# A change to a kernel

A Trainium2 kernel in raw Bass. Each change is traced through the code before it is run; then its result is given, and at the end why.

## The inputs

From the reference program:

~~~python
D_MODEL = 1024
BATCH = 1
SEQ = 512
DEPTH = 2
N_MIXERS = 2
S5_GROUP = 16
S5_GROUPS = D_MODEL // S5_GROUP
S5_STATE = 64
N_HEADS = 16
HEAD_DIM = D_MODEL // N_HEADS
IDX_HEADS = 8
IDX_DIM = 64
TOPK_MAX = 256
Q_BLOCK = 128
ROPE_THETA = 10000.0
D_FF = ((8 * D_MODEL // 3 + 255) // 256) * 256
N_S5 = (DEPTH + 1) // 2
N_DSA = DEPTH // 2
DSA_PROJ = 3 * D_MODEL + IDX_HEADS * IDX_DIM + IDX_DIM + IDX_HEADS
EPS = 1e-6
DEPTH_2 = 1
HEAD_DIM_2 = 64
MEM_LEN = 256
NORM_EPS = 1e-6
NEG = -1e30
SCALE = HEAD_DIM_2 ** -0.5
A_HEADS = 4
A_CONFIGS = ((128, 1), (512, 4), (2048, 16))
B_HEADS = 4
SB_BLOCK = 128
C_HEADS = 4
C_KV_HEADS = 2
C_WINDOW = 128
D_HEADS = 4
MOBA_BLOCK = 256
MOBA_TOPK = 3
MOBA_QCHUNK = 16
BAND_BLOCK = 128
REL_BUCKETS = 32
REL_MAX_DIST = 2048
A_BIAS_LO = 0
C_BIAS_LO = A_HEADS
D_BIAS_LO = A_HEADS + C_HEADS
REL_HEADS = A_HEADS + C_HEADS + D_HEADS
X_HEADS = 4
X_HEAD_DIM = 64
X_W = X_HEADS * X_HEAD_DIM
X_SCALE = X_HEAD_DIM ** -0.5
def setup_inputs(seed=0):
    out = dict(first_inputs(seed))
    for name, value in second_inputs(seed + 1).items():
        if name != "x":
            out[name + "_2"] = value
    return out
def setup_inputs(seed=0):
    import zlib
    import numpy as np
    out = dict(_drawn_inputs(seed))
    spreads = {}
    factors = {'s5_lambda_re': 8.0,
     'dsa_q_norm': 8.0,
     'dsa_k_norm': 8.0,
     'g_mix_2': 3.471,
     'g_group_2': 4.552,
     'sinks_2': 8.0,
     'g_cross_2': 8.0,
     'g_mem_2': 8.0,
     'g_mlp_2': 4.118,
     'g_final_2': 2.745}
    for name, (base, spread) in spreads.items():
        noise = np.random.default_rng([zlib.crc32(name.encode()), seed]).standard_normal(out[name].shape)
        drawn = base * np.exp(spread * noise) if base else spread * noise
        out[name] = jnp.asarray(drawn.astype(out[name].dtype))
    for name, factor in factors.items():
        out[name] = (out[name] * factor).astype(out[name].dtype)
    return out
~~~

## The kernel

This version passes the check below. Parts that the changes do not touch are left out, as marked.

~~~python
# ... lines 1 to 3 stand in the diff
from concourse import mybir
F32 = mybir.dt.float32
F32R = mybir.dt.float32r
I32 = mybir.dt.int32
ALU = mybir.AluOpType
ACT = mybir.ActivationFunctionType
AX = mybir.AxisListType
P = 128
S = 512
D = 1024
TB = S // P
KT = D // P
EPS = 1e-6
NEG = -1e30
BIG = 2.0 ** 100
G, GH, GP = 64, 16, 64
CH = P // GH
NC = S // CH
GB = P // GH
NB = G // GB
TABS = 4
SEEDED = [0 < b < NB - 1 for b in range(NB)]
CQ = CH // 2
TURN_BANKS, U_EARLY = [5, 1, 6, 0, 2, 0, 7, 6], 5
HD = 64
NH = 16
# ... lines 30 to 38 left out
MEM = 256
NREL = 12
# ... lines 41 to 46 stand in the diff
    row, col = np.arange(P)[:, None], np.arange(P)[None, :]
    masks = np.stack([np.where(col <= row, 0, -NEG), col >= row, col < row], 1).astype(f)
# ... lines 49 to 77 left out
FFN_RUN, FFN_DN = 8, 3
# ... lines 79 to 83 left out
HOUT_SLOT = 125
# ... lines 85 to 90 left out
GLU_PANEL, DSA_PANEL, WO_PANEL, VAB_PANEL = 0, 4, 12, 14
VCD_PANEL, HOUT_PANEL, XO_PANEL, PANELS = 15, 16, 18, 20
FFN_CHUNK, MLP_CHUNK = [0, 3], 6
X_SOFT = 6 * KT
# ... lines 95 to 100 left out
KV_ORDER = (0, 2, 1, 3)
# ... lines 102 to 123 left out
DN_INTO = {1: (0, 0), 2: (0, 0), 3: (0, 1), 4: (1, 0), 5: (1, 1), 6: (0, 1), 7: (1, 1)}
# ... lines 125 to 132 left out
def program(nc, w, out):
    with ExitStack() as ctx:
        def sem(name):
            return ctx.enter_context(nc.semaphore(name))
        def fixed(name, shape, dt=F32):
            return ctx.enter_context(nc.sbuf_tensor(name, shape, dt))
# ... lines 139 to 146 left out
        ident = fixed("ident", [P, P])
        masks = fixed("masks", [P, 3, P])
        sign = fixed("sign", [P, 2])
        gains = fixed("gains", [P, len(GAINS) * KT])
        half_neg = fixed("half_neg", [P, 16])
        minus_one = fixed("minus_one", [P, 1])
        warm = fixed("warm", [P, 1])
        one = fixed("one", [P, 1])
        quarter = fixed("quarter", [P, 1])
        ones = fixed("ones", [P, P])
# ... lines 157 to 165 stand in the diff
        rope_q = fixed("rope_q", [P, 2, TB, HD])
        rope_k = fixed("rope_k", [P, 2, TB, HD])
        gain_qk = fixed("gain_qk", [P, 2, HD])
        head_ss = fixed("head_ss", [P, 3, 8])
        head_rs = fixed("head_rs", [P, 5, 8])
        q_ss = fixed("q_ss", [P, TB, NH])
# ... lines 172 to 178 stand in the diff
        KB = 1024
        region_at = {n: nc.lookup_mloc(t).addr for n, t in (
            ("arena", arena), ("spare", spare), ("x_hi", xT_hi), ("x_lo", xT_lo), ("w_hi", w_hi), ("w_lo", w_lo), ("raw", raw),
            ("x_res", x_res), ("sum_a", sum_a), ("rope", rope), ("rope_q", rope_q), ("rope_k", rope_k))}
        def place(name, where, at, shape, dt=F32):
            return nc.alloc_sbuf_tensor_at(name, shape, dt, offset=region_at[where] + at)
# ... lines 185 to 258 left out
        qT = place("qT", "arena", 16 * KB, [P, KT, S])
        kT = place("kT", "arena", 32 * KB, [P, KT, S])
        v_dsa = place("v_dsa", "arena", 48 * KB, [P, TB, D])
# ... lines 262 to 270 left out
        BLK = [0, 0, 2 * P, 5 * P]
        score = place("score", "spare", 6 * KB, [P, 9 * P])
        ranked = place("ranked", "arena", 64 * KB, [P, 9 * P])
        chosen = place("chosen", "arena", 64 * KB + 36 * P, [P, 9 * P])
        equal = place("equal", "spare", 2 * KB, [P, 512])
        seen = place("seen", "spare", 4 * KB, [P, 512])
        probs = place("probs", "arena", 0, [P, 8, 512])
        probs_t = place("probs_t", "spare", 0, [P, 4, 512])
# ... lines 279 to 284 left out
        hqk = place("hqk", "arena", 16 * KB, [P, 16, S])
        v_ab = place("v_ab", "arena", 48 * KB, [P, TB, 512])
        v_cd = place("v_cd", "arena", 56 * KB, [P, TB, 384])
        bias = place("bias", "arena", 62 * KB, [P, NREL, S])
# ... lines 289 to 299 left out
        kxT = place("kxT", "rope", 0, [P, 2, MEM])
        vx = place("vx", "rope_q", 0, [P, 2, MEM])
        qxT = place("qxT", "arena", 66 * KB, [P, 2, S])
# ... lines 303 to 312 left out
        turned, x_hi_done, x_lo_done = sem("turned"), sem("x_hi_done"), sem("x_lo_done")
# ... lines 314 to 332 left out
        head_sq_done, head_sin, head_added, head_rstd, head_done, q_rstd, key_scaled = (
            sem("head_sq_done"), sem("head_sin"), sem("head_added"), sem("head_rstd"), sem("head_done"), sem("q_rstd"), sem("key_scaled"))
        head_t, head_t_sb, key_cos = sem("head_t"), sem("head_t_sb"), sem("key_cos")
# ... lines 336 to 341 left out
        col_dot, col_max, col_prob, col_inv, col_norm, col_turn, col_turn_sb, col_pv = (
            sem("col_dot"), sem("col_max"), sem("col_prob"), sem("col_inv"), sem("col_norm"), sem("col_turn"), sem("col_turn_sb"),
            sem("col_pv"))
# ... lines 345 to 349 left out
            sem("mem_scale"), sem("mem_t"), sem("mem_t_sb"), sem("ld_kvw"), sem("kv_done"), sem("kv_sb"), sem("kv_out"), sem("ld_kv"))
        xq_sb = sem("xq_sb")
# ... lines 352 to 396 stand in the diff
        HOUT_GROUPS, HOUT_BANKS = ((0, 2), (1, 3)), (0, 1, 2, 3, 4, 6, 7, 5)
        def hout_last(step):
            return step[1] == 1 and step[3] == 1
        def hout_freed(c):
            return sum(not hout_last(step) for step in HOUT_STEPS[:c + 1])
        FIRST_BANKS, LATE_BANKS, PANEL_BANKS = (2, 3, 4, 5), (6, 7, 2, 3), (0, 1, 2, 3)
# ... lines 403 to 411 left out
        def _(sp):
# ... lines 413 to 423 left out
            sp.dma_start(masks[:, :, :], w["c_masks"]).then_inc(ld_masks, 16)
# ... lines 425 to 427 left out
            sp.dma_start(sinks[:, :], w["sinks_2"][0:1, :].broadcast_to([P, 4])).then_inc(ld_qk, 16)
# ... lines 429 to 441 left out
            def tiles(ap):
# ... lines 443 to 450 left out
            for j in range(4):
                for k in range(0, KT, 4):
# ... lines 453 to 455 left out
                    if g == 0:
                        def table_copy(n):
                            side, gs = n // 2, slice(G // TABS * n, G // TABS * n + G // TABS)
                            of, to = slice(GP * side, GP * side + GP), slice(GP - GP * side, P - GP * side)
                            sp.wait_ge(s5_cos, 2 * n + 2)
                            sp.dma_start(tab_s[to, gs, :], tab_s[of, gs, :]).then_inc(s5_tab[n], 16)
                            sp.dma_start(tab_c[to, gs, :], tab_c[of, gs, :]).then_inc(s5_tab[n], 16)
# ... lines 463 to 541 left out
            sp.dma_start(kxT[:, :, :].rearrange("p m n -> p (m n)"), kv_dram[:, 0, :]).then_inc(ld_kv, 16)
            sp.dma_start(vx[:, :, :].rearrange("p m n -> p (m n)"), kv_dram[:, 1, :]).then_inc(ld_kv, 16)
# ... lines 544 to 586 left out
        def _(pool):
# ... lines 588 to 692 left out
            def head_add(e):
                if e < TB:
                    pool.wait_ge(n_free, bank_freed(DSA_PANEL, e))
# ... lines 696 to 707 left out
            def query_rstd(tb):
                pool.wait_ge(n_free, bank_freed(head_panel("q1"), tb))
                rsqrt(q_ss[:, tb, :], q_ss[:, tb, :], NH, 1.0 / HD).then_inc(q_rstd, 1)
# ... lines 711 to 716 left out
            for name in HEADS[:5]:
# ... lines 718 to 734 left out
                if name == "k1":
                    pool.wait_ge(key_scaled, 2)
# ... lines 737 to 743 stand in the diff
                    pool.tensor_tensor(inv_sum[:, c], row_sum[:, c], minus_one[:, 0:1], ALU.pow).then_inc(col_inv, 1)
            split_run(WO_SLOT, 1)
            invert_columns(dsa_units, DSA_UNIT)
# ... lines 747 to 751 left out
            invert_columns(soft_units, SOFT_UNIT)
# ... lines 753 to 765 left out
        def _(act):
            act.dma_start(ident[:, :], w["c_ident"]).then_inc(ld_const, 16)
# ... lines 768 to 777 left out
            def square(first, last):
                act.wait_ge(ld_x, 16)
                for s in range(first, last):
                    if s >= 1:
                        act.wait_ge(s5_sq, s)
                    act.activation(junk[:, :], xp[:, s, :], ACT.Square, accum_out=ssq[:, s:s + 1]).then_inc(s5_sq, 1)
            act.wait_ge(ld_mem, 16)
            for m in range(2):
                if m:
                    act.wait_ge(mem_sq, 1)
                act.activation(mem_junk[:, :], mem[:, m, :], ACT.Square, accum_out=ssq[:, 32 + m:33 + m]).then_inc(mem_sq, 1)
            act.wait_ge(s5_ang, 1)
            act.activation(small[:, 12, :], small[:, 11, :], ACT.Sin).then_inc(s5_sin, 1)
            act.activation(small[:, 13, :], small[:, 11, :], ACT.Sin, scale=0.5).then_inc(s5_sin, 1)
            act.wait_ge(ld_late, 16)
            act.wait_ge(mem_rstd, 1)
            for m in range(2):
                act.activation(mem_diag[:, m, :], ident[:, :], ACT.Copy, scale=rstd[:, 32 + m:33 + m]).then_inc(mem_scale, 1)
# ... lines 796 to 804 left out
            def rows_scaled(first, last):
                act.wait_ge(s5_rstd, 1)
                for s in range(first, last):
                    of, at = slice(NC * (s // CQ), NC * (s // CQ) + NC), s % CQ
                    act.activation(u[:, :, s, :], xp[of, at, :].rearrange("p (g h) -> p g h", h=GH), ACT.Copy, scale=rstd[of, at:at + 1]).then_inc(s5_u, 1)
# ... lines 810 to 815 left out
            act.activation(pw_is[:, :, :], pw_i[:, :, :], ACT.Copy, scale=sign[:, 1:2]).then_inc(s5_pw_is, 1)
# ... lines 817 to 819 left out
            def table(n):
                side, at = n // 2, G // TABS * (n % 2)
                rows, gs, of = slice(GP * side, GP * side + GP), slice(G // TABS * n, G // TABS * n + G // TABS), slice(at, at + G // TABS)
                act.wait_ge(s5_turns, 1)
                act.activation(tab_s[rows, gs, :], turns[rows, of, :], ACT.Sin, scale=6.283185)
                act.activation(turns[rows, of, :], turns[rows, of, :], ACT.Abs).then_inc(s5_cos, 1)
                act.wait_ge(s5_cos, 2 * n + 1)
                act.activation(tab_c[rows, gs, :], turns[rows, of, :], ACT.Sin, bias=quarter[rows, :], scale=-6.283185).then_inc(s5_cos, 1)
# ... lines 828 to 892 left out
            def turn_hi(j0, n, gain=None, width=S, dst=xT_hi, view=None, banks=4, k0=0, order=range(KT), at=0):
                for n_th in range(k0, n):
# ... lines 895 to 899 left out
                    act.activation(o, i, ACT.Copy, scale=1.0 if gain is None else gains[:, gain * KT + k:gain * KT + k + 1]).then_inc(x_hi_done, 1)
# ... lines 901 to 904 left out
            def row_squares(count, tb, cols, at):
                if count:
                    act.wait_ge(row_sq, count)
                act.activation(sq_junk[:, 0:cols.stop - cols.start], x_res[:, tb, cols], ACT.Square, accum_out=ssq[:, at:at + 1]).then_inc(row_sq, 1)
# ... lines 909 to 915 left out
            def right_row(n, tb):
                act.wait_ge(row_rstd, TB * n + tb + 1)
                act.activation(x_n[:, tb, 512:D], x_res[:, tb, 512:D], ACT.Copy, scale=rstd[:, tb:tb + 1]).then_inc(norm_right, 1)
# ... lines 919 to 924 left out
            def half_hi(j0, gain, banks, i):
                act.wait_ge(turned, turns_until(j0) + i + 1)
                for q in range(2):
                    k, half = 2 * (i % 4) + q, slice(256 * (i // 4), 256 * (i // 4) + 256)
                    ins = act.activation(xT_hi[:, k, half], PS[:, banks[i], 256 * q:256 * q + 256], ACT.Copy,
                                         scale=gains[:, gain * KT + k:gain * KT + k + 1])
# ... lines 931 to 1108 left out
            def index_relu(e):
                n = P * (e // NI + 2)
                act.wait_ge(idx_dot, e + 1)
                act.activation(PS[:, e % 4, 0:n], PS[:, e % 4, 0:n], ACT.Relu, scale=HD ** -0.5).then_inc(idx_relu, 1)
# ... lines 1113 to 1118 left out
            act.wait_ge(n_free, bank_freed(DSA_PANEL, TB - 1))
            act.activation(ki_raw[:, :, :], PS[:, 3, 0:TB * (HD + NI)].rearrange("p (t n) -> p t n", n=HD + NI), ACT.Copy).then_inc(n_free, TB)
            act.wait_ge(n_free, bank_freed(DSA_PANEL + 1, TB - 1))
# ... lines 1122 to 1144 left out
            def values_out(name, first, last):
                c = 512 * int(name[1])
                for tb in range(first, last):
                    panel_wait(head_panel(name), tb, head_slot(name) + 1)
                    act.activation(v_dsa[:, tb, c:c + 512], PS[:, 4 + tb, :], ACT.Copy).then_inc(n_free, 1)
# ... lines 1150 to 1171 left out
            head_turned(3, kT, 0)
            for n in range(TB, 2 * TB - 2):
# ... lines 1174 to 1215 stand in the diff
            values_out("v1", 2, 3)
# ... lines 1217 to 1223 stand in the diff
            norm_halves(2, n_free, TB * (WO_PANEL + 3), 4 * KT, 3, FIRST_BANKS + LATE_BANKS, WO_SLOT + 5)
            ffn_act(1)
            def tiles_out(g, ti, dst, scale=1.0, width=S, pair=None, between=None):
                pair = ti % 2 if pair is None else pair
                act.wait_ge(t_first, tiles_first(ti))
                act.activation(dst[:, 0, :], PS[:, 2 * pair, 0:width], ACT.Copy, scale=scale).then_inc(xq_sb, 1)
                if between is not None:
                    between()
                act.wait_ge(w_used, g + 1)
                act.activation(dst[:, 1, :], PS[:, 2 * pair + 1, 0:width], ACT.Copy, scale=scale).then_inc(t_free, 1)
# ... lines 1234 to 1256 left out
            def stick_copy(t):
# ... lines 1258 to 1261 left out
                act.activation(probs_t[:, t % 4, 0:cols], PS[:, 6, 0:cols], ACT.Copy).then_inc(st_turn_sb, 1)
# ... lines 1263 to 1316 left out
            stick_out(1)
            round_run(VCD_SLOT + 2, 1)
# ... lines 1319 to 1325 stand in the diff
            act.wait_ge(grp_sum, 2)
            act.activation(ssq[:, 16:32], PS[:, 5, :].rearrange("p (a b) -> p a b", b=32)[:, :, 0], ACT.Copy).then_inc(grp_sq, 1)
            round_run(HOUT_SLOT + 2, 2)
            norm_early(4, n_free, TB * (HOUT_PANEL + 2))
            round_run(HOUT_SLOT + 4, 1)
            norm_sq(4, n_free, TB * (HOUT_PANEL + 3))
# ... lines 1332 to 1339 stand in the diff
            norm_early(5, n_free, TB * (XO_PANEL + 2))
            norm_sq(5, n_free, TB * (XO_PANEL + 3))
# ... lines 1342 to 1384 left out
        def _(dve):
# ... lines 1386 to 1392 left out
            tt, ts, stt = dve.tensor_tensor, dve.tensor_scalar, dve.scalar_tensor_tensor
            dve.wait_ge(const_set, 1)
            dve.memset(neg_max[:, 0:1], 0.0).then_inc(t_free, 2)
            dve.memset(neg_max[:, 1:2], 0.0).then_inc(n_free, TB)
# ... lines 1397 to 1419 left out
            ts(pt(11), pt(9), 3.1415925, -3.1415925, ALU.min, ALU.max).then_inc(s5_ang, 1)
# ... lines 1421 to 1461 left out
            for side in range(2):
                rows, gs = slice(GP * side, GP * side + GP), slice(G // 2 * side, G // 2 * side + G // 2)
# ... lines 1464 to 1656 left out
            def dn_add_row(cc, i, t):
                p = dn_order(cc)[i]
                rows, col = DN_INTO[p]
# ... lines 1660 to 1789 left out
            for j, (dst, scale) in enumerate(((rope_q, -HD ** -0.5), (rope_k, 1.0))):
                g = gain_qk[:, j, :].unsqueeze(1).broadcast_to([P, TB, HD])
                link(tt(dst[:, 0, :, :], rope[:, 0, :, :], g, ALU.mult))
                for half in range(2):
                    to, of = slice(32 * half, 32 * half + 32), slice(32 - 32 * half, 64 - 32 * half)
# ... lines 1795 to 1798 left out
            ts(sinks_neg[:, :], sinks[:, :], -1.0, None, ALU.mult).then_inc(qk_tables, 1)
# ... lines 1800 to 1840 left out
            for tb in range(TB):
                if tb < TB - 1:
                    dve.wait_ge(n_ready, 3 * DSA_PANEL + tb + 1)
# ... lines 1844 to 1852 left out
            for half in range(2):
                to, of = slice(32 * half, 32 * half + 32), slice(32 - 32 * half, 64 - 32 * half)
# ... lines 1855 to 1859 left out
            def index_score(e):
# ... lines 1861 to 1864 left out
                if h == 0:
# ... lines 1866 to 1868 left out
                    stt(sc[:, n - P:n], PS[:, e % 4, n - P:n], w_idx[:, b, h:h + 1], masks[:, 0, :], ALU.mult, ALU.subtract).then_inc(idx_sum, 1)
# ... lines 1870 to 1880 left out
            def choose(b):
# ... lines 1882 to 1889 left out
                link(ts(rk, sc, least, BIG, ALU.is_le, ALU.mult))
                link(dve.tensor_reduce(above[:, :], rk, AX.X, ALU.add, negate=True))
                link(ts(eq[:, 0:n], sc, least, BIG, ALU.is_equal, ALU.mult))
                link(dve.tensor_tensor_scan(sn[:, 0:n], one[:, 0:1].broadcast_to([P, n]), eq[:, 0:n], above[:, 0:1], ALU.mult, ALU.add))
# ... lines 1894 to 1904 stand in the diff
                    if u0 == DSA_UNIT:
                        dve.wait_ge(q_rstd, TB)
# ... lines 1907 to 1917 stand in the diff
                    if gained:
# ... lines 1919 to 1935 stand in the diff
                index_score(i)
# ... lines 1937 to 1962 left out
            for t in range(4):
# ... lines 1964 to 1970 stand in the diff
            def stick_break(p):
                cols, s = stick_units[2 * p][1].shape[1], 2 * (p % 3)
                lg, rest, diagonal = taken[:, s:s + 2, 0:cols], stay[p % 2][:, :, 0:cols], slice(cols - P, cols)
                dve.wait_ge(st_sig, p + 1)
                link(tt(rest[:, :, diagonal], rest[:, :, diagonal], masks[:, 1, :].unsqueeze(1).broadcast_to([P, 2, P]), ALU.max))
                link(tt(lg[:, :, diagonal], lg[:, :, diagonal], masks[:, 2, :].unsqueeze(1).broadcast_to([P, 2, P]), ALU.mult))
# ... lines 1977 to 1979 left out
                tt(lg[:, :, 0:cols - 1], lg[:, :, 0:cols - 1], rest[:, :, 1:cols], ALU.mult).then_inc(st_prob, 1)
# ... lines 1981 to 1987 stand in the diff
                if i == 0:
# ... lines 1989 to 1991 left out
                link(ts(xT_hi[:, k, :], o, group_gain(k), None, ALU.mult))
                stt(xT_lo[:, k, :], o, group_gain(k), f32(xT_hi[:, k, :]), ALU.mult, ALU.subtract).then_inc(stick_x, 1)
            dve.wait_ge(ld_bias_t, 16)
            columns_dve(soft_units, SOFT_UNIT, X_SOFT, soft_columns, 0, 6, True, stick_rows)
# ... lines 1996 to 2067 left out
            ts(x_out[:, 3, 0:512], x_out[:, 3, 0:512], rstd[:, 3:4], None, ALU.mult).then_inc(x_final, 1)
        @block.tensor
        def _(pe):
            mm, tr = pe.matmul, pe.transpose
# ... lines 2072 to 2160 left out
            def s5_rotate_in(b):
                pe.wait_ge(s5_rot, b + 1)
                bank = 5 if b < NB - 1 else 3
# ... lines 2164 to 2335 left out
            def n_slot_first(g, par, ni, n, j0):
                banks = 2 * PANEL_BANKS
                pe.wait_ge(w_split, raw_of(g) + 1)
                def rows(i, tb):
# ... lines 2340 to 2357 left out
                rows(1, 3).then_inc(w_used, 1)
# ... lines 2359 to 2365 left out
            def turn_normed(n, upper_first=False):
                def turn(k, tb):
                    ins = tr(PS[:, k, P * tb:P * tb + P], x_n[:, tb, P * k:P * k + P], ident[:, :])
                    if tb == TB - 1:
                        ins.then_inc(turned, 1)
# ... lines 2371 to 2389 left out
            def dn_product(cc, i, half, t):
                p = dn_order(cc)[i]
                fresh, (hi, lo), (w_h, w_l) = p not in DN_BEHIND, hs_of(cc), dn_w(cc, i, half)
                ms, rows = dn_part(cc, half), slice(P * t, P * t + P)
# ... lines 2394 to 2397 left out
            def dn_lo_ready(cc, i, half):
                p = dn_order(cc)[i]
                if p in DN_QUARTER:
                    pe.wait_ge(dn_lo_pool, 6 * cc + 2 * dn_raws(cc).index(i) + half + 1)
                else:
                    pe.wait_ge(dn_lo_dve, 8 * cc + 2 * DN_SUM[p] + half + 1)
            def dn_bank_free(cc, i, t):
                p = dn_order(cc)[i]
                if p in DN_BEHIND:
                    pe.wait_ge(dn_added, 14 * cc + 2 * dn_order(cc).index(DN_BEHIND[p]) + t + 1)
            def dn_pe(cc, tiles_free, panels, products=DN):
# ... lines 2409 to 2412 left out
                for i in range(products):
                    if dn_order(cc)[i] == 2:
                        pe.wait_ge(t_free, tiles_free)
                    if cc in DN_TAILS and i < 4:
                        pe.wait_ge(hs_last_lo, 3 * DN_TAILS.index(cc) + (1, 2, 2, 3)[i])
# ... lines 2418 to 2434 left out
            def ffn_pe(layer, n, j0, freed, panels):
# ... lines 2436 to 2443 left out
                last, turn = FFN_CHUNK[layer] + FFN_DN - 1, (1 + 2 * layer, (2 * PANEL_BANKS, FIRST_BANKS + LATE_BANKS)[layer], (2, 5)[layer] * KT)
# ... lines 2445 to 2497 left out
            def index_first(place):
                if place == 0:
                    turn_index_keys()
                if place == 1:
                    pe.wait_ge(n_free, bank_freed(DSA_PANEL + 1, TB - 1))
# ... lines 2503 to 2523 left out
            panel(head_slot("k0"), head_panel("k0"))
# ... lines 2525 to 2562 stand in the diff
                if place == 2:
                    turn_heads(4)
                if place in (4, 5):
                    pe.wait_ge(head_t_sb, 20)
# ... lines 2567 to 2573 stand in the diff
            g = WO_SLOT + 2
            n_slot(g, g % 2, WO_PANEL + 1, range(4), xT_hi, xT_lo, True, False)
# ... lines 2576 to 2592 left out
            def stick_dots(p):
# ... lines 2594 to 2597 left out
                for t in (2 * p, 2 * p + 1):
                    q, k, half = stick_units[t][0], stick_units[t][1], HD * (t % 2)
                    mm(PS[:, 4 + t % 2, 0:k.shape[1]], q[half:half + HD], k[half:half + HD], start=True, stop=True).then_inc(st_dot, 1)
# ... lines 2601 to 2631 left out
            mm(PS[0:NREL, 5, 0:BIAS_W - 512], table[:, :], basis[:, 512:BIAS_W], start=True, stop=True).then_inc(bias_row, 1)
# ... lines 2633 to 2635 left out
            for name, (first, n) in WOVEN.items():
                if name == "ck":
                    hin_single(name, lambda h: stick(first + h))
                else:
                    hin_tile(name, lambda h: stick(first + h - 4 + n) if h >= 4 - n else None)
            def soft_ahead(place):
                if place == 2:
                    pe.wait_ge(st_out, 2)
                if place in (4, 5):
                    if place == 4:
                        pe.wait_ge(t_free, HIN_TILE + 10)
# ... lines 2647 to 2653 stand in the diff
                for hp in range(2):
                    for group in range(4):
                        ins = mm(PS[32 * group:32 * group + 32, 5, :], ones[:, 0:32], squares[2 * group + hp][:, :],
                                 start=hp == 0, stop=hp == 1)
                ins.then_inc(grp_sum, 1)
            def turn_sums():
                pe.wait_ge(grp_row, 1)
                for tb in range(TB):
                    ins = tr(PS[:, 5, P * tb:P * tb + P], sum_rows[:, P * tb:P * tb + P], ident[:, :])
                ins.then_inc(grp_sum, 1)
            for c, (j, s, tb, i) in enumerate(HOUT_STEPS):
                g, bank = HOUT_SLOT + 2 * j + s, HOUT_BANKS[c % 8]
# ... lines 2666 to 2668 left out
                if c == 0:
                    pe.wait_ge(x_lo_done, X_SOFT + 4)
                if 5 <= c < 7:
                    pe.wait_ge(x_lo_done, X_SOFT + c)
# ... lines 2673 to 2682 left out
                for hp in range(2):
                    k, cols = 2 * HOUT_GROUPS[s][i] + hp, slice(512 * (2 * i + hp), 512 * (2 * i + hp) + 512)
                    ins = three(PS[:, bank, :], w_hi[:, par, cols], w_lo[:, par, cols], xT_hi[:, k, P * tb:P * tb + P],
                                xT_lo[:, k, P * tb:P * tb + P], False, hp == 0, hp == 1)
# ... lines 2687 to 2691 left out
            turn_normed(4)
            def mem_ahead(k):
# ... lines 2694 to 2701 stand in the diff
            par = XO_SLOT % 2
            pe.wait_ge(w_split, raw_of(XO_SLOT) + 1)
            def xo_part(j, tb, k):
                if k == 0:
                    pe.wait_ge(n_free, TB * (XO_PANEL + j) + tb + 1)
                pe.wait_ge(x_lo_done, X_MEM + 1 + (k if tb < 3 else 1))
# ... lines 2708 to 2737 left out
def laid_out(inputs):
# ... lines 2739 to 2743 left out
    rows = [np.asarray(inputs[n]).reshape(-1, P) for n in ("norm_mix", "norm_ffn", "g_mix_2", "g_cross_2", "g_mem_2", "g_mlp_2")]
# ... lines 2745 to 2770 left out
~~~

## The check

Each version is built for the chip and then run in the instruction-level simulator with its race detector on. The run must end, and the outputs must be finite and agree with the reference within bounds. A version can fail by a data race, a semaphore race, a deadlock, NaN or inf, wrong values, a read of memory that it has not written, or a refusal by the build. The simulator fills memory that was never written with NaN and refuses most reads of bytes that still belong to an earlier tile.

## Change 1, to the kernel above

~~~diff
--- before.py
+++ after.py
@@ -1,3 +1,4 @@
+from collections import namedtuple
 from contextlib import ExitStack
 import numpy as np
 import concourse.bass as bass
@@ -41,6 +42,27 @@
 BUCKETS = 32
 BIAS_W = S + P - 1
 SLOT = 2048
+STATS = 16
+Unit = namedtuple("Unit", "q k mask v scale at sink tile pack half off")
+Part = namedtuple("Part", "pairs widths ends first last")
+def packed(packs):
+    units = []
+    for p, blocks in enumerate(packs):
+        off = 0
+        for block in blocks:
+            units += [Unit(*u, p, half, off) for half, u in enumerate(block)]
+            off += block[0][1].shape[1]
+    of = [[t for t, u in enumerate(units) if u.pack == p] for p in range(len(packs))]
+    tiles = range(1 + max(u.tile for u in units))
+    return units, Part(of, [sum(units[t].k.shape[1] for t in ts if units[t].half == 0) for ts in of], [ts[-1] + 1 for ts in of],
+                       [min(u.pack for u in units if u.tile == g) for g in tiles], [max(u.pack for u in units if u.tile == g) for g in tiles])
+def pack_order(blocks, ends_short=False):
+    packs = []
+    for a in range(0, len(blocks), 2):
+        x, y = blocks[a], blocks[a + 1]
+        packs += [[x[0], x[2]], [x[3]], [x[1], y[1]]]
+        packs += [[y[3]], [y[0], y[2]]] if ends_short and a + 2 == len(blocks) else [[y[0], y[2]], [y[3]]]
+    return packs
 GAINS = ["norm_mix0", "norm_mix1", "norm_ffn0", "norm_ffn1", "g_mix", "g_cross", "g_mem", "g_mlp", "g_group", "s5_d"]
 def shape_constants():
     f = np.float32
@@ -157,9 +179,9 @@
         ssq = fixed("ssq", [P, 64])
         rstd = fixed("rstd", [P, 64])
         r8 = fixed("r8", [P, G])
-        neg_max = fixed("neg_max", [P, 8])
-        row_sum = fixed("row_sum", [P, 8])
-        inv_sum = fixed("inv_sum", [P, 8])
+        neg_max = fixed("neg_max", [P, STATS])
+        row_sum = fixed("row_sum", [P, STATS])
+        inv_sum = fixed("inv_sum", [P, STATS])
         sinks = fixed("sinks", [P, 4])
         sinks_neg = fixed("sinks_neg", [P, 4])
         rope = fixed("rope", [P, 2, TB, HD])
@@ -172,7 +194,7 @@
         w_idx = fixed("w_idx", [P, TB, NI])
         top = fixed("top", [P, 8])
         above = fixed("above", [P, 1])
-        sink_e = fixed("sink_e", [P, 8])
+        sink_e = fixed("sink_e", [P, STATS])
         sum_a = fixed("sum_a", [P, 4, 512])
         g_last = fixed("g_last", [P, D])
         PS = ctx.enter_context(nc.psum_tensor("PS", [P, 8, 512], F32))
@@ -352,45 +374,51 @@
         block = ctx.enter_context(nc.Block())
         def f32(ap):
             return ap.bitcast(F32)
-        dsa_units = []
-        for hp in range(NH // 2):
-            for b in ((0, 2, 1, 3) if hp < NH // 2 - 1 else (2, 3, 1, 0)):
-                mask = masks[:, 0, :] if b == 0 else chosen[:, BLK[b]:BLK[b] + P * (b + 1)]
-                for h in (2 * hp, 2 * hp + 1):
-                    dsa_units.append((qT[:, hp, P * b:P * b + P], kT[:, hp, 0:P * (b + 1)], mask,
-                                      [v_dsa[:, k, HD * h:HD * h + HD] for k in range(b + 1)], q_ss[:, b, h:h + 1], P * b, None))
+        def dsa_block(hp, b):
+            mask = masks[:, 0, :] if b == 0 else chosen[:, BLK[b]:BLK[b] + P * (b + 1)]
+            return [(qT[:, hp, P * b:P * b + P], kT[:, hp, 0:P * (b + 1)], mask, [v_dsa[:, k, HD * h:HD * h + HD] for k in range(b + 1)],
+                     q_ss[:, b, h:h + 1], P * b, None, hp) for h in (2 * hp, 2 * hp + 1)]
+        dsa_units, DSA_PART = packed(pack_order([[dsa_block(hp, b) for b in range(TB)] for hp in range(NH // 2)], True))
         def dsa_columns(x, g):
             return x[:, g, :], PS[:, 6 + g % 2, :]
         HYBRID = {"a": (0, 2, 0, v_ab, 0), "b": (4, 6, None, v_ab, 256), "c": (8, 10, 4, v_cd, 0), "d": (12, 14, 8, v_cd, 128)}
-        def hybrid_units(group):
+        def hybrid_block(group, hp, b):
             q_at, k_at, rel, v, v_at = HYBRID[group]
-            units = []
-            for hp in range(2):
-                for b in ((2, 3, 1, 0) if group == "d" and hp else (0, 2, 1, 3)):
-                    for i in range(2):
-                        first = max(0, b - 1) if group == "c" else 0
-                        h = KV_ORDER[2 * hp + i] if group == "c" else 2 * hp + i
-                        k_tile = 0 if group == "c" else hp
-                        v_cols = v_at + HD * (i if group == "c" else h)
-                        units.append((hqk[:, q_at + hp, P * b:P * b + P], hqk[:, k_at + k_tile, P * first:P * (b + 1)],
-                                      None if rel is None else bias[:, rel + h, 0:P * (b + 1 - first)][:, ::-1],
-                                      [v[:, k, v_cols:v_cols + HD] for k in range(first, b + 1)], -1.0, P * b, h if group == "c" else None))
-            return units
-        soft_units = hybrid_units("a") + hybrid_units("c") + hybrid_units("d")
-        stick_units = hybrid_units("b")
+            first = max(0, b - 1) if group == "c" else 0
+            block = []
+            for i in range(2):
+                h = KV_ORDER[2 * hp + i] if group == "c" else 2 * hp + i
+                k_tile = 0 if group == "c" else hp
+                v_cols = v_at + HD * (i if group == "c" else h)
+                block.append((hqk[:, q_at + hp, P * b:P * b + P], hqk[:, k_at + k_tile, P * first:P * (b + 1)],
+                              None if rel is None else bias[:, rel + h, 0:P * (b + 1 - first)][:, ::-1],
+                              [v[:, k, v_cols:v_cols + HD] for k in range(first, b + 1)], -1.0, P * b, h if group == "c" else None,
+                              2 * "acdb".index(group) + hp))
+            return block
+        def hybrid_blocks(group):
+            return [[hybrid_block(group, hp, b) for b in range(TB)] for hp in range(2)]
+        soft_units, SOFT_PART = packed(pack_order(hybrid_blocks("a")) + [[x[b], x[b + 2]] for x in hybrid_blocks("c") for b in range(2)]
+                                       + pack_order(hybrid_blocks("d"), True))
+        stick_units = [u for x in hybrid_blocks("b") for b in (0, 2, 1, 3) for u in x[b]]
         SOFT_TILES, STICK_TILES = [0, 1, 4, 5, 6, 7], [2, 3]
         def soft_columns(x, g):
             return x[:, SOFT_TILES[g], :], PS[:, 6 + g % 2, :]
         def group_gain(k):
             return gains[:, 8 * KT + k:8 * KT + k + 1]
-        mem_units = [(qxT[:, h // 2, P * b:P * b + P], kxT[:, h // 2, :], None,
-                      [vx[:, m, HD * h:HD * h + HD] for m in range(2)], None, P * b, None)
-                     for hp in range(2) for b in range(TB) for h in (2 * hp, 2 * hp + 1)]
+        def mem_block(hp, b):
+            return [(qxT[:, hp, P * b:P * b + P], kxT[:, hp, :], None, [vx[:, m, HD * h:HD * h + HD] for m in range(2)], None, P * b, None, hp)
+                    for h in (2 * hp, 2 * hp + 1)]
+        mem_units, MEM_PART = packed([[mem_block(hp, b), mem_block(hp, b + 1)] for hp in range(2) for b in (0, 2)])
         def mem_columns(x, g):
             return x[:, g, :], PS[:, 6 + g, :]
         DSA_UNIT, SOFT_UNIT, MEM_UNIT = 0, 64, 112
-        def dot_bank(u0, t):
-            return (t + (2 if u0 == MEM_UNIT else 0)) % 4
+        PARTS = {DSA_UNIT: DSA_PART, SOFT_UNIT: SOFT_PART, MEM_UNIT: MEM_PART}
+        PACK_AT = {DSA_UNIT: 0, SOFT_UNIT: len(DSA_PART.pairs), MEM_UNIT: len(DSA_PART.pairs) + len(SOFT_PART.pairs)}
+        def dots_of(u0, u):
+            bank = 2 * ((u.pack + (u0 == MEM_UNIT)) % 2) + u.half
+            return PS[:, bank, u.off:u.off + u.k.shape[1]]
+        def probs_of(u, ring):
+            return probs[:, (2 * u.pack + u.half) % ring, u.off:u.off + u.k.shape[1]]
         def turns_until(j0):
             return j0 - (KT if j0 > 3 * KT else 0) - (6 if j0 > X_SOFT else 0) - (2 if j0 > X_MEM else 0)
         HOUT_STEPS = [(j, s, tb, i) for j in range(2) for s in range(2) for i in range(2) for tb in range(TB)]
@@ -737,7 +765,7 @@
                     split_run(g + 3, 1)
             def invert_columns(units, u0):
                 for e in range(len(units)):
-                    c = slice(e % 8, e % 8 + 1)
+                    c = slice(e % STATS, e % STATS + 1)
                     pool.wait_ge(col_prob, u0 + e + 1)
                     if units[e][6] is not None:
                         link(pool.tensor_tensor(row_sum[:, c], row_sum[:, c], sink_e[:, c], ALU.add))
@@ -1174,42 +1202,49 @@
                 key_scale(n)
             head_turned(4, kT, 4)
             round_run(head_slot("v1") + 2, 1)
+            def sink_exponents(units, u0, pack):
+                ts = PARTS[u0].pairs[pack]
+                act.wait_ge(col_max, u0 + ts[-1] + 1)
+                for t in ts[0:2]:
+                    c = slice(t % STATS, t % STATS + 3, 2)
+                    act.activation(sink_e[:, c], neg_max[:, c], ACT.Exp, bias=sinks[:, units[t].sink:units[t].sink + 1])
             def exponent(units, u0, t, ring):
-                cols, c, sink = units[t][1].shape[1], slice(t % 8, t % 8 + 1), units[t][6]
-                p = probs[:, t % ring, 0:cols]
-                act.wait_ge(col_max, u0 + t + 1)
-                if sink is not None:
-                    act.activation(sink_e[:, c], sinks[:, sink:sink + 1], ACT.Exp, bias=neg_max[:, c])
-                if units[t][2] is None:
-                    act.activation(p, PS[:, dot_bank(u0, t), 0:cols], ACT.Exp, bias=neg_max[:, c], accum_out=row_sum[:, c]).then_inc(col_prob, 1)
+                c = slice(t % STATS, t % STATS + 1)
+                p = probs_of(units[t], ring)
+                act.wait_ge(col_max, u0 + (PARTS[u0].ends[units[t].pack] if units[t].mask is None else t + 1))
+                if units[t].mask is None:
+                    act.activation(p, dots_of(u0, units[t]), ACT.Exp, bias=neg_max[:, c], accum_out=row_sum[:, c]).then_inc(col_prob, 1)
                 else:
                     act.activation(p, p, ACT.Exp, bias=neg_max[:, c], scale=-1.0, accum_out=row_sum[:, c]).then_inc(col_prob, 1)
             def columns_act(units, u0, columns, ring=8, gained=False, ahead=0):
-                n = len(units) // 2
+                part, at = PARTS[u0], PACK_AT[u0]
+                n = len(part.pairs)
                 def turned_copy(p):
-                    cols, s = units[2 * p][1].shape[1], 2 * (p % 2)
-                    act.wait_ge(col_turn, u0 + 2 * p + 2)
+                    cols, s = part.widths[p], 2 * (p % 2)
+                    act.wait_ge(col_turn, 2 * (at + p) + 2)
                     if p >= 2:
-                        act.wait_ge(col_pv, u0 // 2 + p - 1)
+                        act.wait_ge(col_pv, at + p - 1)
                     act.activation(probs_t[:, s:s + 2, 0:cols], PS[:, 4:6, 0:cols], ACT.Copy).then_inc(col_turn_sb, 1)
                 def columns_hi(g):
                     o, i = columns(xT_hi, g)
-                    act.wait_ge(col_pv, u0 // 2 + 4 * g + 4)
+                    act.wait_ge(col_pv, at + part.last[g] + 1)
                     if gained:
                         act.activation(squares[SOFT_TILES[g]][:, :], i, ACT.Square).then_inc(soft_sq, 1)
                         act.activation(o, i, ACT.Copy, scale=group_gain(SOFT_TILES[g])).then_inc(x_hi_done, 1)
                     else:
                         act.activation(o, i, ACT.Copy).then_inc(x_hi_done, 1)
                 for p in range(n + 4):
+                    if p >= n and p - 4 in part.last:
+                        columns_hi(part.last.index(p - 4))
                     if 0 <= p - 2 < n:
                         turned_copy(p - 2)
-                    if p == n:
-                        columns_hi(n // 4 - 2)
                     if ahead <= p < n:
-                        exponent(units, u0, 2 * p, ring)
-                        exponent(units, u0, 2 * p + 1, ring)
-                    if p >= 4 and (p - 4) % 4 == 3 and p != n - 1:
-                        columns_hi((p - 4) // 4)
+                        if units[part.pairs[p][0]].sink is not None:
+                            sink_exponents(units, u0, p)
+                        for t in part.pairs[p]:
+                            exponent(units, u0, t, ring)
+                    if p < n and p - 4 in part.last:
+                        columns_hi(part.last.index(p - 4))
             values_out("v1", 0, 2)
             exponent(dsa_units, DSA_UNIT, 0, 8)
             exponent(dsa_units, DSA_UNIT, 1, 8)
@@ -1217,7 +1252,7 @@
             exponent(dsa_units, DSA_UNIT, 2, 8)
             exponent(dsa_units, DSA_UNIT, 3, 8)
             values_out("v1", 3, 4)
-            columns_act(dsa_units, DSA_UNIT, dsa_columns, ahead=2)
+            columns_act(dsa_units, DSA_UNIT, dsa_columns, ahead=1)
             round_run(WO_SLOT + 1, 3)
             norm_early(2, n_free, TB * (WO_PANEL + 2))
             round_run(WO_SLOT + 4, 1)
@@ -1319,7 +1354,7 @@
             for t in range(4):
                 exponent(soft_units, SOFT_UNIT, t, 6)
             panel_out(VCD_PANEL, VCD_SLOT + 1, v_cd, 384)
-            columns_act(soft_units, SOFT_UNIT, soft_columns, 6, True, 2)
+            columns_act(soft_units, SOFT_UNIT, soft_columns, 6, True, 1)
             round_run(HOUT_SLOT + 1, 1)
             act.wait_ge(grp_sum, 1)
             act.activation(sum_rows[:, :], PS[:, 5, :], ACT.Copy).then_inc(grp_row, 1)
@@ -1332,8 +1367,8 @@
             turn_hi(X_XQ, KT, gain=5, banks=8)
             round_run(HOUT_SLOT + 5, 1)
             def mem_first():
-                exponent(mem_units, MEM_UNIT, 0, 8)
-                exponent(mem_units, MEM_UNIT, 1, 8)
+                for t in MEM_PART.pairs[0]:
+                    exponent(mem_units, MEM_UNIT, t, 8)
             tiles_out(XQ_SLOT, XQ_TILE, qxT, HD ** -0.5, pair=0, between=mem_first)
             columns_act(mem_units, MEM_UNIT, mem_columns, ahead=1)
             round_run(XQ_SLOT + 2, 1)
@@ -1894,11 +1929,12 @@
                 link(stt(sn[:, 0:n], sn[:, 0:n], (TOPK - n) * BIG, eq[:, 0:n], ALU.is_le, ALU.mult))
                 tt(chosen[:, cols], rk, sn[:, 0:n], ALU.subtract).then_inc(idx_chosen, 1)
             def columns_row_max(units, u0, t, ring=8):
-                cols, mask, scale, sink = units[t][1].shape[1], units[t][2], units[t][4], units[t][6]
-                p, s, m = probs[:, t % ring, 0:cols], PS[:, dot_bank(u0, t), 0:cols], neg_max[:, t % 8:t % 8 + 1]
-                dve.wait_ge(col_dot, u0 + t + 1)
-                if t >= ring:
-                    dve.wait_ge(col_turn, u0 + t - ring + 1)
+                u = units[t]
+                mask, scale, sink = u.mask, u.scale, u.sink
+                p, s, m = probs_of(u, ring), dots_of(u0, u), neg_max[:, t % STATS:t % STATS + 1]
+                dve.wait_ge(col_dot, u0 + PARTS[u0].ends[u.pack] - 1 + u.half)
+                if 2 * u.pack >= ring:
+                    dve.wait_ge(col_turn, 2 * (PACK_AT[u0] + u.pack) + u.half - ring + 1)
                 if mask is None:
                     dve.tensor_reduce(m, s, AX.X, ALU.max, negate=True).then_inc(col_max, 1)
                 else:
@@ -1907,11 +1943,12 @@
                     dve.tensor_tensor_reduce(p, s, mask, scale, -3 * NEG if sink is None else sinks_neg[:, sink:sink + 1],
                                              ALU.add, ALU.min, m).then_inc(col_max, 1)
             def columns_dve(units, u0, j0, columns, first=0, ring=8, gained=False, during=None):
-                n = len(units) // 2
+                part = PARTS[u0]
+                n = len(part.pairs)
                 def normalise(t):
-                    p = probs[:, t % ring, 0:units[t][1].shape[1]]
+                    p = probs_of(units[t], ring)
                     dve.wait_ge(col_inv, u0 + t + 1)
-                    ts(p, p, inv_sum[:, t % 8:t % 8 + 1], None, ALU.mult).then_inc(col_norm, 1)
+                    ts(p, p, inv_sum[:, t % STATS:t % STATS + 1], None, ALU.mult).then_inc(col_norm, 1)
                 def columns_lo(g):
                     (o, i), (h, i) = columns(xT_lo, g), columns(f32(xT_hi), g)
                     dve.wait_ge(x_hi_done, j0 + g + 1)
@@ -1919,17 +1956,18 @@
                         stt(o, i, group_gain(SOFT_TILES[g]), h, ALU.mult, ALU.subtract).then_inc(x_lo_done, 1)
                     else:
                         tt(o, i, h, ALU.subtract).then_inc(x_lo_done, 1)
-                for t in range(2 * first):
-                    normalise(t)
+                for p in range(first):
+                    for t in part.pairs[p]:
+                        normalise(t)
                 for p in range(n + 5):
                     if first <= p < n:
-                        columns_row_max(units, u0, 2 * p, ring)
-                        columns_row_max(units, u0, 2 * p + 1, ring)
+                        for t in part.pairs[p]:
+                            columns_row_max(units, u0, t, ring)
                     if first <= p - 1 < n:
-                        normalise(2 * p - 2)
-                        normalise(2 * p - 1)
-                    if p >= 5 and (p - 5) % 4 == 3:
-                        columns_lo((p - 5) // 4)
+                        for t in part.pairs[p - 1]:
+                            normalise(t)
+                    if p - 5 in part.last:
+                        columns_lo(part.last.index(p - 5))
                     if during is not None:
                         during(p)
             for i in range(4):
@@ -1964,7 +2002,7 @@
                 columns_row_max(dsa_units, DSA_UNIT, t)
             choose(3)
             dve.wait_ge(idx_chosen, 3)
-            columns_dve(dsa_units, DSA_UNIT, 3 * KT, dsa_columns, 2)
+            columns_dve(dsa_units, DSA_UNIT, 3 * KT, dsa_columns, 1)
             add_panel(WO_PANEL, WO_SLOT + 2, slice(0, 512))
             norm_halves(2, lambda tb: add_row(WO_PANEL + 1, WO_SLOT + 4, slice(512, D), tb), 4 * KT, 3, FIRST_BANKS + LATE_BANKS)
             ffn_dve(1)
@@ -1981,7 +2019,7 @@
             for p in range(NB):
                 stick_break(p)
             def stick_rows(p):
-                i = p - len(soft_units) // 2 - 1
+                i = p - len(SOFT_PART.pairs) - 1
                 if i not in (0, 1):
                     return
                 k, o = STICK_TILES[i], o_stick[i][:, :]
@@ -2525,38 +2563,44 @@
             panel(head_slot("k1"), head_panel("k1"))
             turn_heads(3)
             def columns_dot(units, u0, s_read, t):
-                q, k, half = units[t][0], units[t][1], HD * (t % 2)
-                if t >= 4:
-                    pe.wait_ge(s_read, u0 + t - 3)
-                mm(PS[:, dot_bank(u0, t), 0:k.shape[1]], q[half:half + HD], k[half:half + HD], start=True, stop=True).then_inc(col_dot, 1)
+                u = units[t]
+                rows = slice(HD * u.half, HD * u.half + HD)
+                if u.pack >= 2:
+                    pe.wait_ge(s_read, u0 + PARTS[u0].ends[u.pack - 2])
+                mm(dots_of(u0, u), u.q[rows], u.k[rows], start=True, stop=True).then_inc(col_dot, 1)
             def columns_pe(units, u0, j0, s_read, banks=None, ring=8, ahead=0):
-                n = len(units) // 2
-                def turn(e):
-                    pe.wait_ge(col_norm, u0 + e + 1)
-                    for j in range(len(units[e][3])):
-                        ins = tr(PS[:, 4 + e % 2, P * j:P * j + P], probs[:, e % ring, P * j:P * j + P], ident[:, :])
-                    ins.then_inc(col_turn, 1)
+                part, at = PARTS[u0], PACK_AT[u0]
+                n = len(part.pairs)
+                def turn(p):
+                    for half in range(2):
+                        for t in part.pairs[p][half::2]:
+                            u = units[t]
+                            pe.wait_ge(col_norm, u0 + t + 1)
+                            for j in range(len(u.v)):
+                                cols = slice(P * j, P * j + P)
+                                ins = tr(PS[:, 4 + half, u.off + P * j:u.off + P * j + P], probs_of(u, ring)[:, cols], ident[:, :])
+                        ins.then_inc(col_turn, 1)
                 def weigh(p):
-                    m, at = len(units[2 * p][3]), units[2 * p][5]
-                    pe.wait_ge(col_turn_sb, u0 // 2 + p + 1)
-                    if p >= 8 and p % 4 == 0:
-                        pe.wait_ge(x_lo_done, j0 + p // 4 - 1)
-                    for j in range(m):
-                        for i in range(2):
-                            ins = mm(PS[HD * i:HD * i + HD, 6 + (p // 4) % 2, at:at + P], units[2 * p + i][3][j],
-                                     probs_t[:, 2 * (p % 2) + i, P * j:P * j + P], start=j == 0, stop=j == m - 1)
+                    pe.wait_ge(col_turn_sb, at + p + 1)
+                    for g in (g for g in range(2, len(part.first)) if part.first[g] == p):
+                        pe.wait_ge(x_lo_done, j0 + g - 1)
+                    for t in part.pairs[p][0::2]:
+                        u = units[t]
+                        for j in range(len(u.v)):
+                            for i in range(2):
+                                ins = mm(PS[HD * i:HD * i + HD, 6 + u.tile % 2, u.at:u.at + P], units[t + i].v[j],
+                                         probs_t[:, 2 * (p % 2) + i, u.off + P * j:u.off + P * j + P], start=j == 0, stop=j == len(u.v) - 1)
                     ins.then_inc(col_pv, 1)
                 for p in range(n + 3):
                     if ahead <= p < n:
-                        columns_dot(units, u0, s_read, 2 * p)
-                        columns_dot(units, u0, s_read, 2 * p + 1)
+                        for t in part.pairs[p]:
+                            columns_dot(units, u0, s_read, t)
                     if p == 2 and banks is not None:
                         pe.wait_ge(n_free, banks)
                     if 0 <= p - 2 < n:
                         if p >= 3:
-                            pe.wait_ge(col_turn_sb, u0 // 2 + p - 2)
-                        turn(2 * p - 4)
-                        turn(2 * p - 3)
+                            pe.wait_ge(col_turn_sb, at + p - 2)
+                        turn(p - 2)
                     if p >= 3:
                         weigh(p - 3)
             def attention_ahead(place):
@@ -2567,7 +2611,7 @@
                     for t in (2 * place - 8, 2 * place - 7):
                         columns_dot(dsa_units, DSA_UNIT, col_max, t)
             panel(head_slot("v1"), head_panel("v1"), after=attention_ahead)
-            columns_pe(dsa_units, DSA_UNIT, 3 * KT, col_max, TB * (DSA_PANEL + 9), ahead=2)
+            columns_pe(dsa_units, DSA_UNIT, 3 * KT, col_max, TB * (DSA_PANEL + 9), ahead=1)
             g, last = WO_SLOT, 3 * KT + KT
             n_slot(g, g % 2, WO_PANEL, range(4), xT_hi, xT_lo, True, False, turns=[last - 4, last - 4, last - 1, last])
             n_slot(g + 1, (g + 1) % 2, WO_PANEL, range(4, KT), xT_hi, xT_lo, False, True, turns=[last] * TB)
@@ -2647,7 +2691,7 @@
                     for t in (2 * place - 8, 2 * place - 7):
                         columns_dot(soft_units, SOFT_UNIT, col_max, t)
             panel(VCD_SLOT, VCD_PANEL, 384, after=soft_ahead)
-            columns_pe(soft_units, SOFT_UNIT, X_SOFT, col_max, TB * (VCD_PANEL + 2), 6, 2)
+            columns_pe(soft_units, SOFT_UNIT, X_SOFT, col_max, TB * (VCD_PANEL + 2), 6, 1)
             def group_sums():
                 pe.wait_ge(soft_sq, 6)
                 pe.wait_ge(stick_sq, 2)
@@ -2694,8 +2738,8 @@
                 if k == 3:
                     pe.wait_ge(ld_kv, 32)
                     pe.wait_ge(xq_sb, 1)
-                    columns_dot(mem_units, MEM_UNIT, col_prob, 0)
-                    columns_dot(mem_units, MEM_UNIT, col_prob, 1)
+                    for t in MEM_PART.pairs[0]:
+                        columns_dot(mem_units, MEM_UNIT, col_prob, t)
             t_slot(XQ_SLOT, XQ_SLOT % 2, XQ_TILE, 0, xT_hi, xT_lo, turns=X_XQ + KT, after=mem_ahead)
             pe.wait_ge(t_free, XQ_TILE + 3)
             columns_pe(mem_units, MEM_UNIT, X_MEM, col_prob, ahead=1)
~~~

### Trace

1. Hunks in order.
 - `namedtuple`, `STATS = 16`, `Unit`, `Part`, `packed`, `pack_order`: blocks are grouped into packs sharing a PSUM bank.
 - `neg_max`, `row_sum`, `inv_sum`, `sink_e` grow from 8 to 16 columns.
 - The unit lists become packed lists; `dots_of`, `probs_of`, `PARTS`, `PACK_AT` replace `dot_bank`.
 - Pool: statistics index modulo 16.
 - ACT: `sink_exponents`, new `exponent` waits, pack-wise copies and `columns_hi`; `ahead=1`; `mem_first` runs four units.
 - DVE: row maxima, normalise and `columns_lo` by pack; `first` 2 to 1; `stick_rows` timed by pack count.
 - PE: dots, transposes (banks 4, 5), weighing (6, 7) by pack.

2. Lists by hand. A block tuple has eight fields (q, k, mask, v, scale, at, sink, tile); `Unit(*u, p, half, off)` makes eleven, as declared. Two DSA tiles x, y give [x0,x2], [x3], [x1,y1], [y0,y2], [y3], widths 128+384, 512, 256+256, 512, 512. All fit one bank. That is 16 units in 5 packs, so DSA has 64 units in 20 packs. Soft: a has 5, c has 4 ([x0,x2] 384 wide, [x1,x3] 512), d has 5: 48 units in 14 packs. Mem: 16 units in 4 packs of 512. Bases 0, 64, 112 hold; `PACK_AT` is 0, 20, 34. `units[e][6]` is still sink; `stick_units` keeps its order and fields 0, 1.

3. Can PE write a dots bank while DVE reads its other block? DVE waits `u0 + PARTS[u0].ends[u.pack] - 1 + u.half`. For pack 0 of DSA, ends is 4: half 0 waits for 3 dots, the last being unit 2, the final write to bank 0; half 1 waits for 4. The bank is complete before it is read. Pack p+2 waits `ends[u.pack - 2]` of `col_max`, so all reads of the pack are finished. In mem the masks are None, so ACT also reads PSUM; it waits for `ends` of `col_max`, after DVE has left the pack, and PE waits on `col_prob`. The Trainium skill's PSUM page makes two engines in one bank × quadrant an error; these waits prevent it.

4. Does `start=True` of a second block damage the first? The PSUM page says bits are cleared, not data. Each dot is a single matmul, so nothing accumulates later. In `weigh`, one block finishes its j loop before the next block begins, and the interleaved halves occupy different quadrants. Sums stay whole.

5. The probs ring. Slot is `(2 * u.pack + u.half) % ring`. Ring 8, pack 4, half 0: wait `col_turn >= 2*4+0-8+1 = 1`, the half-0 increment of pack 0; half 1 waits 2. Soft ring 6, pack 3: 40+1 and 40+2, again pack 0 of that phase. Each `turn` increments only after both blocks of that half, so the counts name the right occupant.

6. Are 16 statistics enough? DSA unit 16 is in pack 5; unit 0 was in pack 0. Pack 5 half 0 waits for pack 1 half 0 turned, which follows pack 0. In soft, unit 28 (pack 8) replaces 12 (pack 3) and waits for pack 5 turned; unit 32 (pack 9) replaces 16 (pack 5) and waits for pack 6. Turning follows `col_norm`, which follows `col_inv`, Pool's read and `col_prob`. Across phases, DVE has normalised everything of the earlier one. Mem holds exactly 16 units.

7. Sinks. A c pack such as units 16 to 19 has two blocks of one hp, so 16 and 18 share a sink. `slice(t % STATS, t % STATS + 3, 2)` for 16 is columns 0 and 2; the largest, 29, is 13 and 15, inside 16. ACT waits `col_max` for the whole pack first. `exp(neg_max + sink)` equals the former formula. Pool reads after a later ACT `col_prob`, and ScalarE is strict FIFO by the skill. Each sink slot is used once.

8. Transposes. `part.pairs[p][half::2]` gives units 0, 2 then 1, 3. `turn(q)` waits `col_turn_sb >= at + q`, meaning pack q-1 copied; `turned_copy(p)` waits both halves and reads `widths[p]` columns, all written. `probs_t` pair p%2 is reused after `col_pv >= at + p - 1`, which is pack p-2 weighed. Totals continue across phases at 20 and 34.

9. Output banks 6, 7. DSA last is [2,4,7,9,12,14,17,19], first [0,2,5,7,10,12,15,17]. Tile 2 begins in pack 5 in bank 6 and waits `x_lo_done` for tile 0. Could that hang? Tile 0's `columns_hi` is at ACT trip 6, needing weigh(2) at PE trip 5; `columns_lo` at DVE trip 7, after row max 7 and normalise 6; PE needs it at trip 8, after dot 8 and turn 6. Dot 8 needs row max 6. No cycle. Pack 2 writes banks 6 and 7 while both tiles are legitimately open.

10. Soft last [2,4,6,8,11,13], first [0,2,5,7,9,11]: the gap from a tile's last to its bank's next first is 3 everywhere. With ring 6, DVE row max L+5 needs turn L+2 at PE trip L+4, before the blocked weigh at L+6. This also proceeds. Tail: `columns_hi` falls at ACT trips 15 and 17 of 18; DSA at 21 and 23 of 24; mem at 5 and 7 of 8; DVE's latest is n+4, inside its range.

11. The first packs. PE's unchanged places 4 and 5 issue units 0,1 and 2,3, all pack 0. Row max 0 now needs unit 2 from place 5. ACT's first exponent follows `values_out("v1", 0, 2)`; in soft, exponents 2 and 3 preceded `panel_out` already. No printed line makes place 5 wait on exponent 0. DVE's four maxima precede `choose(3)`; they use blocks 0 and 2, as formerly, and block 3 waits until pack 1. Normalising follows `choose(3)`, so the `equal`/`probs_t` overlap stays ordered.

12. `stick_rows` moves: p is 15 and 16, with `columns_lo(4)` at 16 and `columns_lo(5)` at 18. Does that scramble the head output's `X_SOFT + c` waits? Its products increment `stick_x`, not `x_lo_done`, so 5 and 6 still mean tiles 4 and 5, which free banks 6 and 7. The lines after `if i == 0:` are left out.

13. Mem start. Pack 0 uses banks 2, 3 by `u.pack + (u0 == MEM_UNIT)`, while `tiles_out` with pair 0 reads 0, 1. `xq_sb` covers all 512 columns of hp 0. Pack 1 takes banks 0, 1 after `t_free` reaches `XQ_TILE + 3`. Both tiles' outputs go to banks 6 and 7 without reuse. Rows of 512 fit `probs` and `probs_t`.

14. Operands: the stride-2 two-column ACT access has a `[P,1]` bias and lies in SBUF, which is legal. Growth is 128 bytes per partition; the total cannot be formed. Any use of old pair counts or `dot_bank` in left-out lines cannot be seen.

15. Weighing: no printed access lacks an order, and no cycle was found. The riskiest new access is DVE reading a bank that PE fills with two blocks; `ends[u.pack] - 1 + u.half` closes it. The remaining doubt lies in left-out waits and aliases under the new order. The forecast is a pass.

Verdict before the run: it passes the check (chance of passing: 80 in 100).

### Result

The version passed the check. It also gave the right result on a Trainium2 chip.

## Why change 1 passed

A near version failed with a data race:

~~~text
PsumBankConflict: PSUM bank conflict (core 0): DVE READ(PS) and the earlier PE WRITE(PS) both use PSUM bank 0, partitions 0-31, and nothing orders them: the earlier instruction is PE instruction #3511 and engine DVE is only synchronized with PE instructions through #3497.
Prior Instruction I-11438 :  PE Matmult wait:S[head_t_sb]>=20 out=[dt.float32@PS_set+128:[[4096, 128], [1, 384]]] in=[dt.float32@kT_109_set:[[4096, 64], [1, 384]], dt.float32@qT_108_set+256:[[4096, 64], [1, 128]]] start_tensor_calc=True stop_tensor_calc=True tile_size=(64, 128) tile_position=(0, 0)  update:S[col_dot]++1
[cut]
~~~

From that version to this one:

~~~diff
--- before.py
+++ after.py
@@ -1212,5 +1212,5 @@
                 c = slice(t % STATS, t % STATS + 1)
                 p = probs_of(units[t], ring)
-                act.wait_ge(col_max, u0 + t + 1)
+                act.wait_ge(col_max, u0 + (PARTS[u0].ends[units[t].pack] if units[t].mask is None else t + 1))
                 if units[t].mask is None:
                     act.activation(p, dots_of(u0, units[t]), ACT.Exp, bias=neg_max[:, c], accum_out=row_sum[:, c]).then_inc(col_prob, 1)
@@ -1933,5 +1933,5 @@
                 mask, scale, sink = u.mask, u.scale, u.sink
                 p, s, m = probs_of(u, ring), dots_of(u0, u), neg_max[:, t % STATS:t % STATS + 1]
-                dve.wait_ge(col_dot, u0 + t + 1)
+                dve.wait_ge(col_dot, u0 + PARTS[u0].ends[u.pack] - 1 + u.half)
                 if 2 * u.pack >= ring:
                     dve.wait_ge(col_turn, 2 * (PACK_AT[u0] + u.pack) + u.half - ring + 1)
~~~

The change puts two dot products in one PSUM bank, so the risk is a reader that waits only for its own block. DSA pack 0 holds units 0 to 3: units 0 and 2 fill bank 0, units 1 and 3 bank 1. The passing line `dve.wait_ge(col_dot, u0 + PARTS[u0].ends[u.pack] - 1 + u.half)` waits for 3 dots before bank 0 is read and 4 before bank 1.

The near version waited `u0 + t + 1`, that is 1 for unit 0. Its message names PE I-11438, which writes 384 columns at `PS_set+128` from `kT` rows 0 to 63: unit 2's shape and offset. The DVE reader is not printed; it is likely unit 0's row maximum.

The old kernel had the same kind of wait safely, since `dot_bank` gave each unit a bank of its own. Reuse of the bank is closed by `ends[u.pack - 2]` in `columns_dot`.

The `exponent` hunk guards the memory units, whose ACT reads PSUM too: with `t + 1`, ACT could read one block while DVE reduces the other in that bank. That conflict alone was not run. The deciding rule is the PSUM page's: two engines must not be in one bank × quadrant at once, disjoint columns and two reads included. The message agrees.

The trace in hindsight. Step 3 decided it: it worked out 3 and 4 dots for pack 0 and gave both the DVE and the ACT wait as what keeps the engines apart. Recounted, steps 2, 5, 6, 9, 10, 12 and 13 agree with the code. Step 11 also saw that row maximum 0 depends on unit 2 from place 5, the dot the near message shows. The doubts in steps 12 and 14 rested on left-out lines; the simulator pass and the correct result on the chip settle them for this run.

To carry over. When several matmul outputs are packed into one PSUM bank × quadrant, check that each reader waits for the last write there, or that the later write waits for the reader, and that two reading engines are ordered by bank × quadrant, not by their own columns.
